# A change to a kernel

A Trainium2 kernel in raw Bass. Each change is traced through the code before it is run; then its result is given, and at the end why.

## The inputs

From the reference program:

~~~python
D_MODEL = 2048
BATCH = 1
SEQ = 256
DEPTH = 1
MLA_HEADS = 8
MLA_Q_RANK = 512
MLA_KV_RANK = 256
MLA_NOPE = 128
MLA_ROPE = 64
MLA_V = 128
ROPE_THETA = 10000.0
Q_BLOCK = 128
GLA_HEADS = 4
GLA_DK = D_MODEL // 2 // GLA_HEADS
GLA_DV = D_MODEL // GLA_HEADS
GLA_GATE_RANK = 16
GLA_TAU = 16.0
GLA_CHUNK = 64
D_FF = 5632
CONV_WIDTH = 3
EPS = 1e-6
IN_SIZES = (MLA_Q_RANK, MLA_KV_RANK, MLA_ROPE,
            GLA_HEADS * GLA_DK, GLA_HEADS * GLA_DK, GLA_HEADS * GLA_DV,
            GLA_GATE_RANK, GLA_HEADS * GLA_DV,
            D_MODEL, D_MODEL)
IN_OFFSETS = tuple(int(v) for v in np.cumsum(IN_SIZES)[:-1])
D_IN = int(sum(IN_SIZES))
kernel_name = 'hybrid_mla_gla_convffn_block'
_drawn_inputs = setup_inputs
def setup_inputs(seed: int = 0) -> dict:
    key = jax.random.key(seed)
    ks = jax.random.split(key, 24)
    def dense(k, shape):
        return jax.random.normal(k, (DEPTH,) + shape, jnp.float32) * (shape[0] ** -0.5)
    def gain(k, n):
        return 1.0 + 0.02 * jax.random.normal(k, (DEPTH, n), jnp.float32)
    def bias(k, n):
        return 0.01 * jax.random.normal(k, (DEPTH, n), jnp.float32)
    return {
        'x': jax.random.normal(ks[0], (BATCH, SEQ, D_MODEL), jnp.float32),
        'c': jax.random.normal(ks[1], (BATCH, D_MODEL), jnp.float32),
        'positions': jnp.broadcast_to(jnp.arange(SEQ, dtype=jnp.int32), (BATCH, SEQ)),
        'w_ada': dense(ks[2], (D_MODEL, 6 * D_MODEL)),
        'b_ada': bias(ks[3], 6 * D_MODEL),
        'g_pre_mix': gain(ks[4], D_MODEL),
        'w_in': dense(ks[5], (D_MODEL, D_IN)),
        'g_q_lat': gain(ks[6], MLA_Q_RANK),
        'w_q_up': dense(ks[7], (MLA_Q_RANK, MLA_HEADS * (MLA_NOPE + MLA_ROPE))),
        'g_kv_lat': gain(ks[8], MLA_KV_RANK),
        'w_kv_up': dense(ks[9], (MLA_KV_RANK, MLA_HEADS * (MLA_NOPE + MLA_V))),
        'w_gla_gate_up': dense(ks[10], (GLA_GATE_RANK, GLA_HEADS * GLA_DK)),
        'b_gla_gate': bias(ks[11], GLA_HEADS * GLA_DK),
        'g_gla_out': gain(ks[12], GLA_DV),
        'w_branch_a': dense(ks[13], (MLA_HEADS * MLA_V, D_MODEL)),
        'w_branch_b': dense(ks[14], (GLA_HEADS * GLA_DV, D_MODEL)),
        'w_mix_out': dense(ks[15], (D_MODEL, D_MODEL)),
        'g_post_mix': gain(ks[16], D_MODEL),
        'g_pre_ffn': gain(ks[17], D_MODEL),
        'w_ffn_up': dense(ks[18], (D_MODEL, 2 * D_FF)),
        'conv_w': jax.random.normal(ks[19], (DEPTH, CONV_WIDTH, 2 * D_FF), jnp.float32) * (CONV_WIDTH ** -0.5),
        'conv_b': bias(ks[20], 2 * D_FF),
        'w_ffn_down': dense(ks[21], (D_FF, D_MODEL)),
        'g_post_ffn': gain(ks[22], D_MODEL),
    }
def setup_inputs(seed=0):
    import zlib
    import numpy as np
    out = dict(_drawn_inputs(seed))
    spreads = {}
    factors = {'g_q_lat': 8.0,
     'g_kv_lat': 8.0,
     'b_gla_gate': 8.0,
     'g_gla_out': 27.17,
     'g_post_mix': 5.118,
     'g_pre_ffn': 13.495,
     'conv_b': 31.135,
     'g_post_ffn': 22.482}
    for name, (base, spread) in spreads.items():
        noise = np.random.default_rng([zlib.crc32(name.encode()), seed]).standard_normal(out[name].shape)
        drawn = base * np.exp(spread * noise) if base else spread * noise
        out[name] = __import__('jax').numpy.asarray(drawn.astype(out[name].dtype))
    for name, factor in factors.items():
        out[name] = (out[name] * factor).astype(out[name].dtype)
    return out
~~~

## The kernel

This version passes the check below. Parts that the changes do not touch are left out, as marked.

~~~python
from contextlib import ExitStack
import numpy as np
import concourse.bass as bass
from concourse import mybir
P = 128
F32 = mybir.dt.float32
F32R = mybir.dt.float32r
I32 = mybir.dt.int32
U8 = mybir.dt.uint8
ALU = mybir.AluOpType
ACT = mybir.ActivationFunctionType
AX = mybir.AxisListType.X
D = 2048
S = 256
NT = S // P
H = 8
NOPE, ROPE, VD = 128, 64, 128
# ... lines 18 to 22 left out
FF = 5632
KT = D // P
# ... lines 25 to 38 left out
RING = 4
# ... lines 40 to 59 left out
    for i, (kind, g, k0, nu) in enumerate(PASSES):
# ... lines 61 to 72 left out
def at_pair(kind, g=0, k0=None):
# ... lines 74 to 80 left out
LAT = at_pair("qlat", 0, 12)
MLA = at_pair("gk", 1, 8)
GLA = MLA + 11
OUT = MLA + 21
ROWS = OUT + 24
# ... lines 86 to 88 left out
BANKS = 4
GATE_BANKS = (7, 4)
def ada_schedule():
# ... lines 92 to 94 left out
    for k in range(32, MLA):
        n[k] = 0 if k == LAT + 1 else 1
    for k in list(range(MLA, GLA)) + list(range(OUT, OUT + 8)):
        n[k] = 2
    for k in range(OUT + 8, ROWS):
        n[k] = 1
    for k in range(ROWS + 1, at_pair("mix") + 8):
        n[k] = 0 if PASSES[PAIRS[k][0]][0] == "bb" and PAIRS[k][1] == 3 else 1
    assert [sum(n[:31]), sum(n[31:GLA]), sum(n[GLA:ROWS]), sum(n[ROWS:])] == [48, 32, 32, 32]
# ... lines 104 to 117 left out
def constants():
    ident = np.eye(P, dtype=np.float32)
    rot = np.zeros((P, P), np.float32)
    for b in (0, ROPE):
        for m in range(ROPE // 2):
            rot[b + m + ROPE // 2, b + m] = -1.0
            rot[b + m, b + m + ROPE // 2] = 1.0
    q, k = np.arange(P)[:, None], np.arange(P)[None, :]
    causal = np.where(k <= q, 0.0, -1e30).astype(np.float32)
    inv = 1.0 / (np.float32(THETA) ** (np.arange(0, ROPE, 2, dtype=np.float32) / np.float32(ROPE)))
    inv = np.tile(inv.astype(np.float32), 4)[:, None]
    return np.ascontiguousarray(np.concatenate([ident, rot, causal, inv], axis=1))
def build(nc, ap, out):
# ... lines 131 to 133 left out
    with ctx:
        def sb(name, shape, dt):
            return ctx.enter_context(nc.sbuf_tensor(name, shape, dt))
        def sem(name):
            return ctx.enter_context(nc.semaphore(name))
# ... lines 139 to 141 left out
        acc = sb("acc", [P, D], F32)
# ... lines 143 to 148 left out
        cos_t = sb("cos_t", [P, S], F32)
        sin_t = sb("sin_t", [P, S], F32)
        vec = sb("vec", [P, V_END], F32)
        c_act = sb("c_act", [P, KT], F32)
        mod = sb("mod", [P, 6, KT], F32)
# ... lines 154 to 165 stand in the diff
        ada = at(0, "ada", [P, RING, AC], F32, 16)
        hid_f = at(0, "hid_f", [P, 2, 2, S], F32, 4)
# ... lines 168 to 174 stand in the diff
        v_gla = at(B + 64, "v_gla", [P, NT, GH * DV], F32, 16)
        q_gla = at(B + 80, "q_gla", [P, 8, S], F32, 8)
        k_gla = at(B + 88, "k_gla", [P, 8, S], F32, 8)
        x_tok = at(B + 48, "x_tok", [P, NT, D], F32, 16)
        xn_tok = at(B + 64, "xn_tok", [P, NT, D], F32, 16)
        xn_t = at(B + 96, "xn_t", [P, KT, S], F32, 16)
        h_f = at(B + 112, "h_f", [P, 4, S], F32, 4)
        junk = at(B + 80, "junk", [P, D], F32, 8)
# ... lines 183 to 194 left out
        q_rope_in = at(B + 128, "q_rope_in", [P, 4, S], F32, 4)
        rope_tmp = at(B + 44, "rope_tmp", [P, 2, S], F32, 2)
        lat_r = at(B + 46, "lat_r", [P, 2, S], F32, 2)
        q_nope = at(B + 96, "q_nope", [P, H, S], F32, 8)
# ... lines 199 to 205 stand in the diff
        k_rope_in, lr_t = rope_lr[:, 0], rope_lr[:, 1]
        soft = at(B + 136, "soft", [P, 3, 8], F32, 1)
        w_gate = at(B + 96, "w_gate", [P, GH * DK], F32, 4)
        pre = at(B + 96, "pre", [P, 8, S], F32, 8)
# ... lines 210 to 215 left out
        o_gla = at(B + 96, "o_gla", [P, KT, S], F32, 16)
        o_sq = at(B + 112, "o_sq", [P, 4, S], F32, 4)
        o_r = at(B + 128, "o_r", [P, GH, S], F32, 4)
# ... lines 219 to 234 stand in the diff
        junk_f = at(5, "junk_f", [P, UC], F32, 2)
        ps = ctx.enter_context(nc.psum_tensor("ps", [P, 8, UC], F32))
        x_loaded, rows_loaded, const_loaded = [sem("x_loaded0"), sem("x_loaded1")], sem("rows_loaded"), sem("const_loaded")
# ... lines 238 to 243 left out
        first_loaded = [sem(f"first_loaded{a}") for a in range(KT)]
# ... lines 245 to 252 left out
        mod_ready, mod_psum = sem("mod_ready"), sem("mod_psum")
        dve_step, act_step, pool_step = sem("dve_step"), sem("act_step"), sem("pool_step")
        setup_done = sem("setup_done")
        rows_t, vec_ready, c_ready = sem("rows_t"), sem("vec_ready"), sem("c_ready")
        ssq_x, rms_x, norm_x, xt_psum, xt_copied = (sem("ssq_x"), sem("rms_x"), sem("norm_x"), sem("xt_psum"),
                                                    sem("xt_copied"))
        recip_x, attn_zero, flip_ready = sem("recip_x"), sem("attn_zero"), sem("flip_ready")
        pre_ready, og_folded, half_used, first_used = sem("pre_ready"), sem("og_folded"), sem("half_used"), sem("first_used")
        h_ready, h_hi, h_lo = sem("h_ready"), sem("h_hi"), sem("h_lo")
        angle_ready, table_ready = sem("angle_ready"), sem("table_ready")
        lat_squared, lat_summed, lat_rms, lat_normed, lat_hi, lat_lo = (
            sem("lat_squared"), sem("lat_summed"), sem("lat_rms"), sem("lat_normed"), sem("lat_hi"), sem("lat_lo"))
        rot_ready, rope_done = sem("rot_ready"), sem("rope_done")
        scores_ready, max_ready, exp_done, probs_ready = (sem("scores_ready"), sem("max_ready"), sem("exp_done"),
# ... lines 267 to 278 left out
        rms_y, x1_ready, ssq_1, sum_1, rms_1, recip_1, norm_0, norm_1, x1t_psum, h2_ready, h2_hi, h2_lo = (
            sem("rms_y"), sem("x1_ready"), sem("ssq_1"), sem("sum_1"), sem("rms_1"), sem("recip_1"), sem("norm_0"),
            sem("norm_1"), sem("x1t_psum"),
            sem("h2_ready"), sem("h2_hi"), sem("h2_lo"))
# ... lines 283 to 289 left out
        def ada_count(a):
            return 16 * (a // RING + 1 - KT // RING)
# ... lines 292 to 298 left out
        def spread(col, like):
            return col.to_broadcast(list(like.shape))
# ... lines 301 to 310 left out
        def _(sp):
# ... lines 312 to 317 left out
            qv = w_q_up.rearrange("(k p) (h e) -> p k h e", p=P, e=NOPE + ROPE)
            kvv = w_kv_up.rearrange("(k p) (h e) -> p k h e", p=P, e=NOPE + VD)
            def load_parts(kind, g, n, kt, r):
                if kind == "misc":
                    rs = w_in[kt * P:(kt + 2) * P, :].rearrange("(k p) n -> p k n", p=P)
                    sp.dma_start(raw[:, r, :, 0:320], rs[:, :, C_KV:C_KV + 320]).then_inc(raw_loaded[r], 16)
                    sp.dma_start(raw[:, r, :, 320:384], rs[:, :, C_KR:C_KR + ROPE]).then_inc(raw_loaded[r], 16)
                    sp.dma_start(raw[:, r, :, 384:512], rs[:, :, C_LR:C_LR + P]).then_inc(raw_loaded[r], 16)
                for k in range(2 if kind in ("qup", "kup", "vup") else 0):
# ... lines 327 to 329 left out
                    elif kind == "qup":
                        dst = raw[:, r, k, :].rearrange("p (h e) -> p h e", h=H)
                        src = qv[:, 2 * n + k, :, NOPE:NOPE + ROPE]
# ... lines 333 to 360 left out
            def load_ada(a):
                r = a % RING
                loaded = ada_loaded[r]
                if a < KT + RING:
                    sp.wait_ge(half_used, 14 + 2 * (a - KT + 1))
# ... lines 366 to 387 left out
            for k in range(FFN):
# ... lines 389 to 395 left out
                if k == MOD_3 + 4:
                    sp.wait_ge(acc_zero, 1)
                    sp.dma_start(acc[0:1, :], b_ada[0:1, 2 * D:3 * D]).then_inc(bias_loaded, 16)
                if k == OUT + 10:
                    sp.wait_ge(og_psum, 8)
                    sp.dma_start(gpost_m[:], g_post_mix[0:1, :].to_broadcast([P, D])).then_inc(post_loaded, 16)
# ... lines 402 to 405 left out
            with sp.Fori(0, FF // UC) as g:
                for part in range(2):
                    for j in range(8):
                        load_unit(u0 + 16 * g + 8 * part + j, (u0 + j) % RING,
                                  two_kt(w_ffn_up, 256 * j, part * FF + UC * g))
            k0, t0 = at_pair("down"), first_tile("down")
            for n in range(4):
                for j in range(22):
                    u = 2 * k0 + 22 * n + j
                    load_unit(u, u % RING, two_kt(w_ffn_down, 256 * j, UC * n))
                    if n == 0 and j == RING:
                        sp.wait_ge(tile_ready, t0)
                        sp.dma_start(gpost_f[:], g_post_ffn[0:1, :].to_broadcast([P, D])).then_inc(post_f_loaded, 16)
# ... lines 419 to 423 left out
        def _(pe):
            mm = nc.tensor.matmul
            def tile_free(t, seed=None):
                if seed is not None:
                    pe.wait_ge(seeded, seed + 1)
                elif not isinstance(t, int) or t >= 4:
                    pe.wait_ge(tile_empty, t - 3)
            def pace(still, bank):
                mm(ps[:, bank, 0:64], still[:, 1, 0, 0:P], still[:, 0, 0, 0:64], start=True, stop=True)
            def first_unit(u):
                s, i, half = u % RING, u % FIRST_PASSES, u // FIRST_PASSES
                blocks = [(b, f, k) for b in range(2) for f in range(2) for k in range(2)]
                def product(b, f, k, w, part, start=False, stop=False):
                    return mm(ps[:, 2 * i + b, f * S:(f + 1) * S], w[:, s, k, (2 * b + f) * P:(2 * b + f + 1) * P],
# ... lines 438 to 454 left out
            def busy(n, bank):
                for _ in range(n):
                    mm(ps[:, bank, 0:P], ident, ident, start=True, stop=True)
            def feature_pair(u, t0, kt0, first, last, moving, slot, seed=None, moving_ready=None, bank0=None, paced=False,
                             side=None):
# ... lines 460 to 462 left out
                bank0 = t0 % BANKS if bank0 is None else bank0
                for b in range(2):
                    if first:
                        tile_free(t0 + b, None if seed is None else seed + b)
                        if paced and b == 0:
# ... lines 468 to 473 stand in the diff
                        for j in range(2):
                            s = (slot + j) % RING
                            for k in range(2):
                                kt = kt0 + 2 * j + k
                                opens = first and seed is None and f == 0 and j == 0 and k == 0
                                stop = last and j == 1 and k == 1
                                mm(o, w_hi[:, s, k, cols], moving[:, kt, 0], start=opens, stop=False,
                                   skip_group_check=True)
                                mm(o, w_hi[:, s, k, cols], moving[:, kt, 1], start=False, stop=False,
                                   skip_group_check=True)
                                ins = mm(o, w_lo[:, s, k, cols], moving[:, kt, 0], start=False, stop=stop,
# ... lines 485 to 489 left out
            def token_pair(u, t0, kt0, first, last, still, slot, seed=None, still_lo=None, still_at=0, bank0=None):
# ... lines 491 to 493 left out
                bank0 = t0 % BANKS if bank0 is None else bank0
                for t in range(NT):
                    if first:
                        tile_free(t0 + t, None if seed is None else seed + t)
                    o = ps[:, bank0 + t, :]
                    for j in range(2):
                        s = (slot + j) % RING
                        for k in range(2):
                            kt = kt0 + 2 * j + k
                            tok = slice(t * P, (t + 1) * P)
                            opens = first and seed is None and j == 0 and k == 0
                            mm(o, still[:, kt, 0, tok], w_hi[:, s, k, :], start=opens, stop=False, skip_group_check=True)
                            mm(o, still[:, kt, 0, tok], w_lo[:, s, k, :], start=False, stop=False, skip_group_check=True)
                            ins = mm(o, still[:, kt, 1, tok], w_hi[:, s, k, :], start=False,
# ... lines 508 to 512 left out
            def kup(u, t0):
                pe.wait_ge(lo_done, u + 2)
                for n in range(8):
                    f, s = n % 4, (u + n // 4) % RING
                    if n % 2 == 0:
                        tile_free(t0 + n // 2)
                    o = ps[:, (t0 + n // 2) % BANKS, (n % 2) * S:(n % 2 + 1) * S]
                    for k in range(2):
                        cols = slice(f * P, (f + 1) * P)
                        mm(o, w_hi[:, s, k, cols], lat_s[:, k, 0], start=n % 2 == 0 and k == 0, stop=False,
                           skip_group_check=True)
                        mm(o, w_hi[:, s, k, cols], lat_s[:, k, 1], start=False, stop=False, skip_group_check=True)
                        ins = mm(o, w_lo[:, s, k, cols], lat_s[:, k, 0], start=False, stop=k == 1, skip_group_check=True)
                    if n % 2 == 1:
                        ins.then_inc(tile_ready, 1)
            def vup(u, t0):
                pe.wait_ge(lo_done, u + 2)
                for n in range(4):
                    half, t = n // 2, n % 2
                    s = (u + half) % RING
                    tile_free(t0 + n)
                    tok = slice(t * P, (t + 1) * P)
                    o = ps[:, (t0 + n) % BANKS, :]
                    for k in range(2):
                        mm(o, lat_s[:, k, 0, tok], w_hi[:, s, k, :], start=k == 0, stop=False)
                        mm(o, lat_s[:, k, 0, tok], w_lo[:, s, k, :], start=False, stop=False)
                        ins = mm(o, lat_s[:, k, 1, tok], w_hi[:, s, k, :], start=False, stop=k == 1)
# ... lines 540 to 543 left out
            def half_columns(q, half, opens=True):
                for j in range(4):
                    c0 = (q % 2) * AC + half * UC + j * P
                    ins = mm(column(half, j), acc[:, c0:c0 + P], ones[:, 0:1], start=opens, stop=True,
                             skip_group_check=True)
                ins.then_inc(mod_psum, 1)
            def tensor_ada(a, opens):
                pe.wait_ge(first_loaded[a], 16)
                half = a // 8
                for k in range(2):
                    kt = 2 * (a % 8) + k
                    for j in range(4):
                        mm(column(half, j), ada_slot(a)[:, k * UC + j * P:k * UC + (j + 1) * P], c_act[:, kt:kt + 1],
                           start=opens and k == 0 and j == 0, stop=False, skip_group_check=True)
            def first_columns(q):
                pe.wait_ge(ada_used, KT * (q + 1))
# ... lines 560 to 562 left out
            def mod_columns(n, used):
                pe.wait_ge(ada_used, used)
                pe.wait_ge(mod_ready, n + 4)
                for i in range(KT):
                    ins = mm(ps[:, 4, i:i + 1], acc[:, i * P:(i + 1) * P], ones[:, 0:1], start=True, stop=True)
                ins.then_inc(mod_psum, 1)
            def gate_rows(used):
                pe.wait_ge(ada_used, used)
                for b in range(4):
                    cols = slice(b * UC, (b + 1) * UC)
                    ins = mm(ps[:, 4 + b, :], ones[:], acc[:, cols], start=True, stop=True)
                ins.then_inc(gate_row, 1)
            def lat_sums():
                pe.wait_ge(lat_squared, 1)
                pe.wait_ge(mod_ready, 8)
                for n, (f0, nf) in enumerate(((0, 2), (2, 4))):
                    for i in range(nf):
                        ins = mm(ps[:, 4, n * S:(n + 1) * S], ones[:], lat_sq[:, f0 + i, :], start=i == 0,
                                 stop=i == nf - 1)
                ins.then_inc(lat_summed, 1)
            def rope_rotate():
                pe.wait_ge(tile_empty, first_tile("kup"))
                pe.wait_ge(lat_rms, 2)
                for i in range(4):
                    mm(ps[:, 4 + i // 2, (i % 2) * S:(i % 2 + 1) * S], rot[:], q_rope_in[:, i, :], start=True, stop=True)
# ... lines 588 to 603 stand in the diff
                if h:
                    pe.wait_ge(pt_copied, h)
                for i in range(3):
                    ins = nc.tensor.transpose(ps[:, 5, i * P:(i + 1) * P], probs[:, h % 3, i * P:(i + 1) * P], ident[:])
                ins.then_inc(pt_ready, 1)
            def context(h):
# ... lines 610 to 614 left out
                hv = slice(h * VD, (h + 1) * VD)
                mm(ps[:, 6, 0:S], v_mla[:, 0, hv], probs_t[:, h % 2, 0:S], start=True, stop=False)
                mm(ps[:, 6, P:S], v_mla[:, 1, hv], probs_t[:, h % 2, S:3 * P], start=False, stop=True)\
                    .then_inc(ctx_ready, 1)
            def gate_preact(n):
# ... lines 620 to 624 left out
                for i in range(4):
                    ft = 4 * n + i
                    ins = mm(ps[:, GATE_BANKS[i // 2], (i % 2) * S:(i % 2 + 1) * S], w_gate[0:GR, ft * P:(ft + 1) * P],
                             lr_t[0:GR, :], start=True, stop=True)
                ins.then_inc(gate_psum, 1)
            def level(lv):
# ... lines 631 to 640 left out
                for t in range(NT if lv == 0 else 1):
                    for hd in range(GH):
                        for i in range(2):
                            d = 2 * hd + i
                            if lv == 0:
                                keys = slice(t * P, (t + 1) * P)
                                bank, lhs, rhs = 6 + t, k_gla[:, d, keys], q_gla[:, d, keys]
# ... lines 648 to 651 left out
                            ins = mm(ps[:, bank, hd * P:(hd + 1) * P], lhs, rhs, start=i == 0, stop=i == 1)
                ins.then_inc(level_ready, 1)
            def flip_second():
# ... lines 655 to 657 left out
                ins.then_inc(flip_ready, 1)
            def gla_out(pr):
                if pr < 2:
                    pe.wait_ge(level_taken, LEVELS + 1)
                    pe.wait_ge(tile_empty, START[PAIRS[at_pair("og", 0, 8)][0]][0])
                else:
                    pe.wait_ge(og_copied, pr - 1)
                for i in range(2):
                    ft = 2 * pr + i
                    hd = ft // 4
                    fv = slice(ft * P, (ft + 1) * P)
                    o = ps[:, 6 + pr % 2, i * S:(i + 1) * S]
                    mm(o, v_gla[:, 0, fv], attn0[:, hd, :], start=True, stop=False)
                    ins = mm(ps[:, 6 + pr % 2, i * S + P:(i + 1) * S], v_gla[:, 1, fv], attn1[:, hd, :], start=False,
                             stop=True)
                ins.then_inc(og_psum, 1)
            def gla_norm_sum(hd):
# ... lines 675 to 677 left out
                mm(ps[:, 4 + hd // 2, (hd % 2) * S:(hd % 2 + 1) * S], ones[:], o_sq[:, 0, :], start=True, stop=True)\
# ... lines 679 to 693 left out
            pe.wait_ge(setup_done, 2)
# ... lines 695 to 709 left out
            pe.wait_ge(ada_used, KT)
# ... lines 711 to 721 left out
            for k in range(FIRST_PASSES, FFN):
# ... lines 723 to 740 left out
                elif kind == "mix":
                    token_pair(u, t0, kt0, first, last, merged, slot, None, merged_lo, 2 * m + 2)
                elif kind in ("ba", "bb"):
# ... lines 744 to 750 stand in the diff
                if k == LAT + 1:
                    lat_sums()
                if k == MLA - 2:
# ... lines 754 to 771 left out
                n = k - OUT
# ... lines 773 to 779 left out
                if k == ROWS:
# ... lines 781 to 796 left out
                for q in range(4):
                    kt, t = 2 * b + q // 2, q % 2
                    ins = nc.tensor.transpose(ps[:, b, q * P:(q + 1) * P], xn1[:, t, kt * P:(kt + 1) * P], ident[:])
                ins.then_inc(x1t_psum, 1)
# ... lines 801 to 811 stand in the diff
                for n in range(2):
                    for m in range(11):
                        token_pair(u0 + 44 * g + 22 * n + 2 * m, t0 + 4 * g + 2 * n, 4 * m, m == 0, m == 10, hid,
                                   (u0 + 22 * n + 2 * m) % RING, None, hid_lo, 2 * m + 3, (t0 + 2 * n) % BANKS)
        @block.scalar
        def _(act):
# ... lines 818 to 834 left out
            def split_at(u0, j, t0, p0, nu=8, nt=2, g=None, per=8):
# ... lines 836 to 839 left out
                free = ((pairs_used, p0 + (j - 2) // 2 + 1) if j < nu else (tile_ready, t0 + nt) if j < nu + 2
                        else (pairs_used, p0 + nu // 2 + (j - nu - 2) // 2))
# ... lines 842 to 844 left out
            def as_tile(t, dst):
                bank = t if t < 2 * FIRST_PASSES else t % BANKS
                return two_tiles(bank) if len(dst.shape) == 3 else ps[:, bank, :]
# ... lines 848 to 853 left out
            def home(kind, g, b):
# ... lines 855 to 862 left out
                buf = {"gq": q_gla, "gk": k_gla, "og": og, "ga": gate_a, "gb": gate_b, "qup": q_nope}[kind]
# ... lines 864 to 876 left out
            A(c_act[:], vec[:, V_C:V_C + KT], ACT.Silu).then_inc(c_ready, 1)
# ... lines 878 to 882 left out
            act.wait_ge(setup_done, 2)
            A(stat[:, 2:4], stat[:, 0:2], ACT.Sqrt, bias=eps_t[:], scale=1.0 / D).then_inc(rms_x, 1)
            act.wait_ge(recip_x, 1)
# ... lines 886 to 900 left out
            def lat_square():
                act.wait_ge(tile_empty, START[PAIRS[LAT][0]][0] + 2)
# ... lines 903 to 967 left out
            for k in range(FFN):
# ... lines 969 to 1015 left out
                if k == 10:
                    act.wait_ge(angle_ready, 1)
                    A(cos_t[:], red[:, 0], ACT.Sin).then_inc(table_ready, 1)
# ... lines 1019 to 1047 left out
                if n == 11:
                    act.wait_ge(tile_empty, first_tile("ga"))
                    A(og[:], og[:], ACT.Silu).then_inc(og_silu, 1)
# ... lines 1051 to 1060 left out
                if kind == "bb" and last and g == 3:
                    nc.scalar.preload_act_table(ACT.Sqrt)
                    act.wait_ge(tile_empty, first_tile("mix"))
                    act.wait_ge(merged_lo, KT // 2)
            act.wait_ge(sum_y, 1)
            A(stat[:, 18:20], stat[:, 16:18], ACT.Sqrt, bias=eps_t[:], scale=1.0 / D).then_inc(rms_y, 1)
# ... lines 1067 to 1076 left out
            A(stat[:, 6:8], stat[:, 4:6], ACT.Sqrt, bias=eps_t[:], scale=1.0 / D).then_inc(rms_1, 1)
# ... lines 1078 to 1082 left out
            for b in range(0, 8, 2):
# ... lines 1084 to 1098 left out
                if b == 2:
                    act.wait_ge(acc_zero, 2)
                    nc.scalar.dma_start(acc[0:1, :], b_ada[0:1, 5 * D:6 * D]).then_inc(bias_loaded, 16)
# ... lines 1102 to 1104 left out
            def ffn_group(g, with_ada):
# ... lines 1106 to 1123 left out
                def hidden_hi(b):
                    act.wait_ge(hid_ready, 2 * g + b + 2)
                    A(hid[:, bass.ds(4 * g + 2 * b, 2), 0], hid_f[:, b], ACT.Copy).then_inc(hid_hi, 1)
# ... lines 1127 to 1181 left out
        def _(dve):
            V = nc.vector
            own = Steps(dve, dve_step)
            def chain(ins):
                own.mark(ins)
                own.wait()
# ... lines 1188 to 1208 left out
            def half_ada(a):
# ... lines 1210 to 1213 left out
                for k in range(2):
# ... lines 1215 to 1220 left out
                    if a == 15 and k == 1:
                        ins.then_inc(ada_used, KT)
                    else:
                        ins.then_inc(half_used, 1)
            def ada_unit(a, slot, kt, half, loaded):
# ... lines 1226 to 1228 left out
                if isinstance(kt, int) and kt == 0 and a // ADA_BLOCK != 3:
                    ins = V.tensor_scalar(part, ada[:, slot], c_act[:, 0:1], None, ALU.mult)
                else:
                    ins = V.scalar_tensor_tensor(part, ada[:, slot], c_act[:, bass.ds(kt, 1)], part, ALU.mult, ALU.add)
# ... lines 1233 to 1235 left out
            def angles(step):
                round_c = 12582912.0
                if step == 0:
                    dve.wait_ge(const_loaded, 16)
                    dve.wait_ge(pos_loaded, 16)
                    chain(V.tensor_copy(pos_f[:], pos_i[:]))
                    chain(V.tensor_scalar(ang[:], pos_f[:], inv_freq[:, 0:1], None, ALU.mult))
                elif step == 1:
                    V.tensor_scalar(turn[:, 0], ang[:], float(0.5 / np.pi), 0.25, ALU.mult, ALU.add)
                    chain(V.tensor_scalar(turn[:, 1], ang[:], float(0.5 / np.pi), None, ALU.mult))
                    chain(V.tensor_scalar(turn[:], turn[:], round_c, None, ALU.add))
                    chain(V.tensor_scalar(turn[:], turn[:], -round_c, None, ALU.add))
                    for n in range(2):
                        own.mark(V.scalar_tensor_tensor(red[:, n], turn[:, n], -6.28125, ang[:], ALU.mult, ALU.add))
                    own.wait()
                else:
                    for part in (-0.0019350051879882812, -3.019916050561733e-07):
                        chain(V.scalar_tensor_tensor(red[:], turn[:], part, red[:], ALU.mult, ALU.add))
                    chain(V.tensor_scalar(red[:, 0], red[:, 0], float(np.pi / 2), None, ALU.add))
                    V.tensor_scalar(red[:], red[:], 3.1415925, -3.1415925, ALU.min, ALU.max).then_inc(angle_ready, 1)
            dve.wait_ge(c_ready, 1)
            def take_first_mod(q, half):
                dve.wait_ge(mod_psum, 2 * q + half + 1)
                c0 = 4 * q + 2 * half
                for n in range(2):
                    own.mark(V.tensor_tensor(mod[:, n, c0:c0 + 2], ps[:, 6 + half, 4 * n + 2 * half:4 * n + 2 * half + 2],
                                             vec[:, V_BADA + n * KT + c0:V_BADA + n * KT + c0 + 2], ALU.add))
                own.wait()
                V.scalar_tensor_tensor(mod[:, 1, c0:c0 + 2], mod[:, 1, c0:c0 + 2], 1.0,
                                       vec[:, V_GPRE + c0:V_GPRE + c0 + 2], ALU.add, ALU.mult).then_inc(mod_ready, 1)
                dve.wait_ge(mod_ready, 2 * q + half + 1)
            def input_f(q, half):
                dve.wait_ge(xt_copied, 8)
                for i in range(2 * half, 2 * half + 2):
                    kt = 4 * q + i
                    ins = V.tensor_scalar(h_f[:, i], xn_t[:, kt], mod[:, 1, kt:kt + 1], mod[:, 0, kt:kt + 1],
                                          ALU.mult, ALU.add)
                ins.then_inc(h_ready, 1)
            def input_lo(q, half):
                dve.wait_ge(h_hi, 2 * q + half + 1)
                dve.wait_ge(h_ready, 2 * q + half + 1)
                kts = slice(4 * q + 2 * half, 4 * q + 2 * half + 2)
                V.tensor_tensor(ht[:, kts, 1], h_f[:, 2 * half:2 * half + 2], ht[:, kts, 0].bitcast(F32), ALU.subtract)\
                    .then_inc(h_lo, 1)
            def take_mod(n, dst, base):
                dve.wait_ge(mod_psum, n + 5)
                return V.tensor_tensor(mod[:, dst], ps[:, 4, 0:KT], vec[:, base:base + KT], ALU.add)
            def lat_scale(n):
                dve.wait_ge(lat_rms, n + 1)
                chain(V.reciprocal(lat_r[:, 1 - n], lat_r[:, 1 - n]))
                for i in range(0 if n else 2, 2 if n else 6):
                    gain = V_GKV + i if i < 2 else V_GQ + i - 2
                    ins = V.scalar_tensor_tensor(lat[:, i], lat[:, i], vec[:, gain:gain + 1], lat_r[:, 1 - n], ALU.mult,
                                                 ALU.mult)
                ins.then_inc(lat_normed, 1)
            def lat_low(n):
                dve.wait_ge(lat_hi, n + 1)
                rows = slice(0, 2) if n else slice(2, 6)
                V.tensor_tensor(lat_s[:, rows, 1], lat[:, rows], lat_s[:, rows, 0].bitcast(F32), ALU.subtract)\
                    .then_inc(lat_lo, 1)
            def rope():
                dve.wait_ge(table_ready, 2)
                dve.wait_ge(rot_ready, 1)
                for i in range(4):
                    V.tensor_tensor(rope_tmp[:, i % 2], ps[:, 4 + i // 2, (i % 2) * S:(i % 2 + 1) * S], sin_t[:], ALU.mult)
# ... lines 1301 to 1308 stand in the diff
                    dve.wait_ge(pt_ready, h - 2)
                k = h % 3
                def diagonal(v):
                    return v.rearrange("p (a b) -> p a b", b=2 * P)[:, :, 0:P]
                V.tensor_copy(probs[:, k, P:2 * P], ps[:, 4, P:2 * P])
                bias = causal[:].rearrange("p (o n) -> p o n", o=1).to_broadcast([P, 2, P])
                chain(V.tensor_tensor(diagonal(probs[:, k]), diagonal(ps[:, 4]), bias, ALU.add))
                V.tensor_reduce(soft[:, k, 0:1], probs[:, k, 0:P], AX, ALU.max)
                chain(V.tensor_reduce(soft[:, k, 1:2], probs[:, k, P:3 * P], AX, ALU.max))
                V.tensor_scalar(soft[:, k, 0:2], soft[:, k, 0:2], -MLA_SCALE, None, ALU.mult).then_inc(max_ready, 1)
            def normalise(h):
                dve.wait_ge(exp_done, 2 * h + 2)
                k = h % 3
                chain(V.reciprocal(soft[:, k, 4:6], soft[:, k, 2:4]))
                V.tensor_scalar(probs[:, k, 0:P], probs[:, k, 0:P], soft[:, k, 4:5], None, ALU.mult)
                V.tensor_scalar(probs[:, k, P:3 * P], probs[:, k, P:3 * P], soft[:, k, 5:6], None, ALU.mult)\
# ... lines 1325 to 1328 left out
            def gate_bias(n):
                dve.wait_ge(gate_psum, n + 1)
                for i in range(4):
                    ft = 4 * n + i
                    V.tensor_scalar(suf[:, ft], ps[:, GATE_BANKS[i // 2], (i % 2) * S:(i % 2 + 1) * S],
                                    vec[:, V_BGLA + ft:V_BGLA + ft + 1], None, ALU.add).then_inc(gate_pre, 1)
# ... lines 1335 to 1338 left out
            def first_scale(part):
# ... lines 1340 to 1342 left out
                V.tensor_tensor(q, q, halves(dec, 1)[part], ALU.mult).then_inc(scaled, 1)
            def widen(lv):
# ... lines 1345 to 1349 left out
                V.tensor_tensor(q, q, spread(first, q), ALU.mult).then_inc(scaled, 1)
                V.tensor_tensor(k, k, spread(second, k), ALU.mult).then_inc(scaled, 1)
            def join_blocks(lv):
                first, second = (v[:, :, 0:1] for v in halves(dec, 1 << (lv - 2)))
                dve.wait_ge(scaled, scaled_at(lv))
                V.tensor_tensor(first, first, second, ALU.mult).then_inc(scaled, 1)
            def select(lv):
# ... lines 1357 to 1360 left out
                if lv == 0:
                    dve.wait_ge(attn_zero, 2)
                    V.copy_predicated(attn0[:, :, 0:P], m, by_head(6))
                    V.copy_predicated(attn1[:], m, by_head(7)).then_inc(level_taken, 1)
                elif lv < LEVELS - 1:
                    dve.wait_ge(attn_zero, 3)
                    V.copy_predicated(attn_c[:], m, by_head(6 + lv % 2)).then_inc(level_taken, 1)
                else:
                    V.tensor_copy(attn0[:, :, P:S], by_head(6)).then_inc(level_taken, 1)
                    dve.wait_ge(flip_ready, 1)
# ... lines 1371 to 1388 left out
            def og_fold(hd):
                dve.wait_ge(og_squared, hd + 1)
                V.tensor_tensor(o_sq[:, 0:2], o_sq[:, 0:2], o_sq[:, 2:4], ALU.add).then_inc(og_folded, 1)
                dve.wait_ge(og_folded, 2 * hd + 1)
                V.tensor_tensor(o_sq[:, 0], o_sq[:, 0], o_sq[:, 1], ALU.add).then_inc(og_folded, 1)
# ... lines 1394 to 1400 left out
            for a in range(8):
                if a == 1:
                    dve.wait_ge(rms_x, 1)
                    V.reciprocal(stat[:, 2:4], stat[:, 2:4]).then_inc(recip_x, 1)
# ... lines 1405 to 1419 left out
            for k in range(FFN):
# ... lines 1421 to 1484 left out
                if k == MOD_3:
                    take_mod(4, 3, V_BADA + 3 * KT).then_inc(mod_ready, 1)
# ... lines 1487 to 1497 left out
                if kind == "ba" and last:
                    for b in range(2):
                        dve.wait_ge(tile_ready, t0 + b + 1)
                        dst = gate_a[:, 4 * g + 2 * b:4 * g + 2 * b + 2]
                        V.tensor_tensor(dst, two_tiles((t0 + b) % BANKS), dst, ALU.mult).then_inc(tile_empty, 1)
# ... lines 1503 to 1508 left out
                if kind == "bb" and last:
                    for b in range(2):
# ... lines 1511 to 1515 left out
                        V.tensor_tensor(gate_b[:, kts], gate_b[:, kts], gate_a[:, kts], ALU.add).then_inc(merged_ready, 1)
# ... lines 1517 to 1525 left out
            for n in range(4):
                t, cols = n // 2, slice(n % 2 * AC, n % 2 * AC + AC)
                V.scalar_tensor_tensor(x1[:, t, cols], x1[:, t, cols], stat[:, 18 + t:19 + t], x_again[:, t, cols], ALU.mult,
                                       ALU.add).then_inc(x1_ready, 1)
# ... lines 1530 to 1534 left out
            V.tensor_reduce(stat[:, 4:6], stat[:, 24:28].rearrange("p (t n) -> p t n", t=2), AX, ALU.add).then_inc(sum_1, 1)
# ... lines 1536 to 1538 left out
            for c, t in ((0, 0), (1, 0), (2, 0), (3, 0), (3, 1)):
                cols = slice(c * UC, (c + 1) * UC)
                V.tensor_scalar(xn1[:, t, cols], x1[:, t, cols], stat[:, 6 + t:7 + t], None, ALU.mult).then_inc(norm_0, 1)
            dve.wait_ge(mod_ready, 10)
            for b in range(1, 8, 2):
# ... lines 1544 to 1550 left out
                for q in (b - 1, b):
                    dve.wait_ge(h2_hi, q + 1)
                    ks = slice(2 * q, 2 * q + 2)
                    V.tensor_tensor(h2t[:, ks, 1], h2_f[:, ks], h2t[:, ks, 0].bitcast(F32), ALU.subtract)\
                        .then_inc(h2_lo, 1)
# ... lines 1556 to 1570 left out
            def ffn_group(g, with_ada):
# ... lines 1572 to 1596 left out
                def hidden_lo(b):
                    dve.wait_ge(hid_hi, 2 * g + b + 1)
                    kts = bass.ds(4 * g + 2 * b, 2)
                    V.tensor_tensor(hid[:, kts, 1], hid_f[:, b], hid[:, kts, 0].bitcast(F32), ALU.subtract)\
# ... lines 1601 to 1627 left out
            with dve.Fori(0, 8) as g:
                ffn_group(g, True)
            with dve.Fori(8, FF // UC) as g:
                ffn_group(g, False)
            own.n = n0 + 8 * (FF // UC)
            u0, t0 = 2 * at_pair("down"), first_tile("down")
            def finish(t):
                dve.wait_ge(rms_f, t + 1)
                chain(V.reciprocal(stat[:, 22 + t:23 + t], stat[:, 22 + t:23 + t]))
                dve.wait_ge(tile_empty, t0 + 7 + t)
                for part_t, c0, nc0 in OUT_PARTS:
                    if part_t == t:
                        part = f_tok[:, t, c0:c0 + nc0]
                        V.scalar_tensor_tensor(part, part, stat[:, 22 + t:23 + t], x1[:, t, c0:c0 + nc0], ALU.mult, ALU.add)\
                            .then_inc(out_ready, 1)
            for g in range(2):
                for n in range(2):
# ... lines 1645 to 1650 left out
                    for t in range(NT):
                        m, bank = 2 * n + t, (t0 + 2 * n + t) % BANKS
# ... lines 1653 to 1656 left out
                        cols = slice((2 * g + n) * UC, (2 * g + n + 1) * UC)
                        if g and n:
                            V.tensor_reduce(stat[:, 20 + t:21 + t], stat[:, 8 + 4 * t:12 + 4 * t], AX, ALU.add)\
                                .then_inc(sum_f, 1)
                        V.tensor_tensor(f_tok[:, t, cols], ps[:, bank, :], gg_f[:, cols], ALU.mult)\
                            .then_inc(tile_empty, 1)
                        if g and n:
                            finish(t)
        @block.gpsimd
# ... lines 1666 to 1671 stand in the diff
            pool.wait_ge(dec_ready, 2)
            nc.gpsimd.memset(attn_c[:], 0.0).then_inc(attn_zero, 1)
            pool.wait_ge(mod_psum, 9)
            nc.gpsimd.memset(acc[:], 0.0).then_inc(acc_zero, 1)
            pool.wait_ge(mod_psum, 10)
            nc.gpsimd.memset(acc[:], 0.0).then_inc(acc_zero, 1)
def vector_rows(inputs):
    names = ("b_ada", "c", "g_pre_mix", "g_q_lat", "g_kv_lat", "b_gla_gate", "g_gla_out", "g_pre_ffn", "conv_b", None, "conv_w")
    parts = [np.zeros((V_CW - V_CB) * P - 2 * FF, np.float32) if n is None else np.asarray(inputs[n]).reshape(-1)
# ... lines 1681 to 1684 left out
def interleaved(w_ada):
    w = np.asarray(w_ada)
    first = w[..., :2 * D].reshape(1, D, 2, 2 * D // UC, UC // 2).swapaxes(2, 3).reshape(1, D, 2 * D)
    return np.ascontiguousarray(np.concatenate([first, w[..., 2 * D:]], axis=-1))
def kernel(**inputs):
# ... lines 1690 to 1700 left out
    for n, a in arrays.items():
        t = nc.dram_tensor(n, a.shape, mybir.dt.from_np(a.dtype), kind="ExternalInput").ap()
        args.append(t[0] if n[3:].startswith("w_") else t)
    out = nc.dram_tensor("out", (1, S, D), F32, kind="ExternalOutput").ap()
# ... lines 1705 to 1707 left out
~~~

## The check

Each version is built for the chip and then run in the instruction-level simulator with its race detector on. The run must end, and the outputs must be finite and agree with the reference within bounds. A version can fail by a data race, a semaphore race, a deadlock, NaN or inf, wrong values, a read of memory that it has not written, or a refusal by the build. The simulator fills memory that was never written with NaN and refuses most reads of bytes that still belong to an earlier tile.

## Change 1, to the kernel above

~~~diff
--- before.py
+++ after.py
@@ -154,12 +154,12 @@
         eps_t = sb("eps_t", [P, 1], F32)
         stat = sb("stat", [P, 32], F32)
         cap_kb = 139 * 1024
-        def at(kb, name, shape, dt, size_kb):
+        def at(kb, name, shape, dt, size_kb, shift=0):
             words = 1
             for n in shape[1:]:
                 words *= n
             assert words * 4 <= size_kb * 1024 and (kb + size_kb) * 1024 <= cap_kb, name
-            with nc.sbuf_tensor(name + "_before", [P, max(kb, 0) * 256 + 8], F32):
+            with nc.sbuf_tensor(name + "_before", [P, max(kb, 0) * 256 + 8 + shift // 4], F32):
                 with nc.sbuf_tensor(name, shape, dt) as t:
                     pass
             return t
@@ -168,7 +168,7 @@
         conv_a = at(4, "conv_a", [P, 4, S], F32, 4)
         conv_v = at(8, "conv_v", [P, 4, S], F32, 4)
         B = 16
-        cap_kb = (B + 137) * 1024
+        cap_kb = (B + 139) * 1024
         ht = at(B + 0, "ht", [P, KT, 2, S], F32R, 32)
         ot = at(B + 32, "ot", [P, H, 2, S], F32R, 16)
         og = at(B + 48, "og", [P, KT, S], F32, 16)
@@ -199,7 +199,7 @@
         k_nope = at(B + 104, "k_nope", [P, H, S], F32, 8)
         v_mla = at(B + 112, "v_mla", [P, NT, H * VD], F32, 8)
         q_rope = at(B + 120, "q_rope", [P, 4, S], F32, 4)
-        k_rope = at(B + 124, "k_rope", [P, S], F32, 1)
+        k_rope = at(B + 137, "k_rope", [P, 2, S], F32, 2)
         probs = at(B + 125, "probs", [P, 3, 4 * P], F32, 6)
         probs_t = at(B + 131, "probs_t", [P, 2, 3 * P], F32, 3)
         rope_lr = at(B + 134, "rope_lr", [P, 2, S], F32, 2)
@@ -219,16 +219,16 @@
         og_s = at(B + 0, "og_s", [P, KT, 2, S], F32R, 32)
         gate_a = at(B + 80, "gate_a", [P, KT, S], F32, 16)
         gate_b = at(B + 112, "gate_b", [P, KT, S], F32, 16)
-        merged = at(B + 32, "merged", [P, KT, 2, S], F32R, 32)
-        gg_m = at(B + 64, "gg_m", [P, D], F32, 8)
+        merged = at(B + 32, "merged", [P, KT, 2, S], F32R, 32, 320)
         gpost_m = at(B + 72, "gpost_m", [P, D], F32, 8)
+        gg_m = gpost_m
         x_again = at(B + 96, "x_again", [P, NT, D], F32, 16)
         x1 = at(B + 121, "x1", [P, NT, D], F32, 16)
         xn1 = at(B + 80, "xn1", [P, NT, D], F32, 16)
         h2_f = at(B + 32, "h2_f", [P, KT, S], F32, 16)
         junk_m = at(B + 112, "junk_m", [P, D], F32, 8)
         h2t = at(B + 0, "h2t", [P, KT, 2, S], F32R, 32)
-        hid = at(B + 32, "hid", [P, FF // P, 2, S], F32R, 88)
+        hid = at(B + 32, "hid", [P, FF // P, 2, S], F32R, 88, 320)
         f_tok = at(B + 0, "f_tok", [P, NT, D], F32, 16)
         gg_f = at(B + 16, "gg_f", [P, D], F32, 8)
         gpost_f = at(B + 24, "gpost_f", [P, D], F32, 8)
@@ -468,6 +468,8 @@
                             pace(moving, bank0)
                     for f in range(2):
                         if side is not None and b == 0 and f == 1:
+                            if side < BANKS:
+                                tile_free(t0 + 1)
                             pace(moving, side)
                         o = ps[:, bank0 + b, f * S:(f + 1) * S]
                         cols = slice((2 * b + f) * P, (2 * b + f + 1) * P)
@@ -588,16 +590,16 @@
                 mm(ps[:, 6, 0:S], rot[:], k_rope_in[:], start=True, stop=True).then_inc(rot_ready, 1)
             def scores(h):
                 if h == 0:
+                    pe.wait_ge(setup_done, 4)
                     pe.wait_ge(rope_done, 5)
                     pe.wait_ge(tile_empty, first_tile("vup"))
                 else:
                     pe.wait_ge(max_ready, h)
-                p0 = ROPE * (h % 2)
                 for t in range(NT):
                     o = ps[:, 4, t * P:t * P + (t + 1) * P]
                     tok, keys = slice(t * P, (t + 1) * P), slice(0, (t + 1) * P)
                     mm(o, q_nope[:, h, tok], k_nope[:, h, keys], start=True, stop=False)
-                    ins = mm(o, q_rope[p0:p0 + ROPE, h // 2, tok], k_rope[p0:p0 + ROPE, keys], start=False, stop=True)
+                    ins = mm(o, q_rope[:, h // 2, tok], k_rope[:, h % 2, keys], start=False, stop=True)
                 ins.then_inc(scores_ready, 1)
             def transpose_probs(h):
                 pe.wait_ge(probs_ready, h + 1)
@@ -744,7 +746,8 @@
                     feature_pair(u, t0, kt0, first, last, ot if kind == "ba" else og_s, slot, None,
                                  og_lo if kind == "bb" else None, None, True)
                 else:
-                    side = 5 if k in (12, 22, 32) or kind == "og" and k < LAT and g == 0 else None
+                    side = (5 if k in (12, 22, 32, OUT - 8, OUT + 2) or kind == "og" and k < LAT and g == 0
+                            else 7 if k == OUT + 10 else (t0 + 1) % BANKS if k == ROWS + 1 else None)
                     feature_pair(u, t0, kt0, first, last, ht, slot, SEEDS[i], h_lo, None, kind in ("ga", "gb"), side)
                 if k in (11, 21, 31):
                     first_columns((k - 1) // 10)
@@ -801,11 +804,15 @@
             pe.wait_ge(h2_hi, 1)
             pe.wait_ge(h2_ready, 1)
             u0, t0, s0 = 2 * FFN, first_tile("ffn"), 2 * FFN % RING
-            with pe.Fori(0, 11) as g:
+            def ffn_group(g, side):
                 for part in range(2):
                     for m in range(4):
                         feature_pair(u0 + 16 * g + 8 * part + 2 * m, t0 + 4 * g + 2 * part, 4 * m, m == 0, m == 3, h2t,
-                                     (s0 + 2 * m) % RING, None, h2_lo, (t0 + 2 * part) % BANKS, part == 1)
+                                     (s0 + 2 * m) % RING, None, h2_lo, (t0 + 2 * part) % BANKS, part == 1,
+                                     side if part == 0 and m == 0 else None)
+            ffn_group(0, (t0 + 1) % BANKS)
+            with pe.Fori(1, 11) as g:
+                ffn_group(g, None)
             gate_rows(6 * ADA_BLOCK)
             u0, t0 = 2 * at_pair("down"), first_tile("down")
             with pe.Fori(0, 2) as g:
@@ -1301,8 +1308,11 @@
                     chain(V.tensor_tensor(q_rope[:, i], q_rope_in[:, i], cos_t[:], ALU.mult))
                     V.tensor_tensor(q_rope[:, i], q_rope[:, i], rope_tmp[:, i % 2], ALU.add).then_inc(rope_done, 1)
                 V.tensor_tensor(rope_tmp[:, 0], ps[:, 6, 0:S], sin_t[:], ALU.mult)
-                chain(V.tensor_tensor(k_rope[:], k_rope_in[:], cos_t[:], ALU.mult))
-                V.tensor_tensor(k_rope[:], k_rope[:], rope_tmp[:, 0], ALU.add).then_inc(rope_done, 1)
+                chain(V.tensor_tensor(k_rope_in, k_rope_in, cos_t[:], ALU.mult))
+                for n in range(2):
+                    part = slice(n * ROPE, (n + 1) * ROPE)
+                    ins = V.tensor_tensor(k_rope[part, n], k_rope_in[part], rope_tmp[part, 0], ALU.add)
+                ins.then_inc(rope_done, 1)
             def mask_and_max(h):
                 dve.wait_ge(scores_ready, h + 1)
                 if h >= 3:
@@ -1666,6 +1676,8 @@
         def _(pool):
             nc.gpsimd.memset(eps_t[:], EPS).then_inc(setup_done, 1)
             nc.gpsimd.memset(ones[:], 1.0).then_inc(setup_done, 1)
+            for n in range(2):
+                nc.gpsimd.memset(k_rope[(1 - n) * ROPE:(2 - n) * ROPE, n], 0.0).then_inc(setup_done, 1)
             pool.wait_ge(gate_psum, 2)
             nc.gpsimd.memset(attn0[:], 0.0).then_inc(attn_zero, 1)
             nc.gpsimd.memset(attn1[:], 0.0).then_inc(attn_zero, 1)
~~~

### Trace

1. Hunks in order.
- `at` gains `shift`, which pads the `_before` tensor by `shift // 4` words.
- `cap_kb` goes from B+137 to B+139.
- `k_rope` moves from B+124 (1 KiB) to B+137, shape `[P, 2, S]`, 2 KiB.
- `merged` and `hid` get shift 320; `gg_m` becomes an alias of `gpost_m` at B+72.
- `feature_pair`: `tile_free(t0 + 1)` before the side `pace` when `side < BANKS`.
- `scores`: new `pe.wait_ge(setup_done, 4)`; the rope matmul uses 128 partitions of `q_rope` and `k_rope[:, h % 2, keys]`.
- `side`: bank 5 at OUT-8 and OUT+2, bank 7 at OUT+10, bank `(t0 + 1) % BANKS` at ROWS+1.
- TensorE ffn loop: group 0 peeled with a side bank, `Fori(1, 11)` for the rest.
- `rope`: in-place multiply on `k_rope_in`, two 64-partition adds into `k_rope`.
- GpSimd: two memsets of `k_rope` halves, each incrementing `setup_done`.

2. `setup_done`: the increments. All come from GpSimd as printed:
`memset(eps_t[:], EPS).then_inc(setup_done, 1)`,
`memset(ones[:], 1.0).then_inc(setup_done, 1)`,
then for n=0 `memset(k_rope[64:128, 0], 0.0)` and for n=1 `memset(k_rope[0:64, 1], 0.0)`, each +1. The total goes from 2 to 4. No wait stands between any of the four; the first pool wait is `pool.wait_ge(gate_psum, 2)` after them.

3. `setup_done`: the waits. `pe.wait_ge(setup_done, 2)` and `act.wait_ge(setup_done, 2)` are unchanged. ScalarE follows its wait with `A(stat[:, 2:4], ..., bias=eps_t[:], ...)`; TensorE reads `ones` in `half_columns` and later. Before the change, 2 was the total, so the value 2 meant both memsets had finished. The new wait for 4 is again the total, so `scores(0)` is safely behind both zero fills.

4. Can the value 2 now be reached without `eps_t` and `ones` complete? The Trainium skill, GPSIMD Engine Reference, states that consecutive Pool instructions are no barrier between the Q7 cores: each core starts the next instruction once its own share is done, and an instruction completes when all eight cores have signalled. Its PSUM page calls the GpSimd queue strict FIFO, and every core, idle or not, reports for every instruction. Each core takes the memsets in order, so instruction 3 cannot collect all eight reports before each core has passed instructions 1 and 2. By that reading increments of one compute engine arrive in order, and the count 2 belongs to `eps_t` and `ones`. The kernel depends on the same in-order counting elsewhere: `attn_zero` is waited at 2 in `select(0)` while a third pool memset also increments it, though there a `pool.wait_ge(dec_ready, 2)` separates them. Here nothing separates increments 2 and 3, so the semaphore may pass 2 on its way to 4 before a waiter looks; a `>=` wait is still met correctly. The suspicion is lowered, not removed: write completion across cores with different partition ranges is the soft point.

5. `k_rope` location. B+137 KiB to B+139 KiB, that is 153 to 155 KiB plus the 32-byte pad. Neighbours: `soft` at B+136 claims 1 KiB and uses 3·8·4 = 96 bytes; `x1` at B+121 with 16 KiB ends exactly at B+137; `rope_lr` ends at B+136. The old cap was B+137, so no earlier B-based tensor reaches these bytes, and the early memsets overwrite nothing live. The total of SBUF cannot be formed, since the fixed `sb` allocations are left out; the assert holds with (137+2) = 139.

6. Who writes `k_rope` before `scores` reads it? GpSimd writes partitions 64–127 of plane 0 and 0–63 of plane 1. VectorE writes `k_rope[0:64, 0]` and `k_rope[64:128, 1]`. The four regions are disjoint and cover all. TensorE waits `setup_done` 4 and `rope_done` 5; the fifth `rope_done` increment sits on the last add, behind the n=0 add on the same in-order queue. For h=0, plane 0 has zeros below partition 64's boundary on the odd head's rows, so head 1's q rows contribute nothing; h=7 uses `q_rope[:, 3]`, plane 1, rows 64–127 live. The sums match the old slices.

7. The `rope` adds. `chain` waits on the in-place multiply, which follows the `rope_tmp[:, 0]` write. Both SBUF inputs of each add start at the same partition (0, then 64). Is the in-place write to `k_rope_in` ordered after TensorE's read in `rope_rotate`? `dve.wait_ge(rot_ready, 1)` closes it, as that increment is on the matmul that reads `k_rope_in`.

8. Shift of `merged`. It spans B+32 KiB+320 to B+64 KiB+320 bytes. The overrun hit the old `gg_m` at B+64, now removed. It also covers the first 320 bytes of `v_gla`, last read by `gla_out`; `merged` is written in the "bb" passes, after `og_psum` reaches 8 and behind the og chain. `x_tok`/`xn_tok` are long dead. The lines that write `merged` are left out.

9. Shift of `hid`. It ends at B+120 KiB+320; `x1` starts at B+121, and it stays clear by 704 bytes. The start at B+32 KiB+320 is above `h2t` and `gpost_f`, both ending at B+32.

10. `gg_m = gpost_m`. The product of the gate row and `gpost_m` becomes an in-place elementwise write over the DMA's data, loaded under `post_loaded`. The lines that form and read `gg_m` are left out.

11. Side banks below BANKS. At ROWS+1 and ffn group 0, `tile_free(t0 + 1)` waits `tile_empty >= t0 - 2`, the same wait that b=1 makes next; at ROWS+1 it shows the bank evacuated, and at ffn group 0 `pe.wait_ge(h2_ready, 1)` does. `pace` writes `ps[:, bank, 0:64]` with `start=True`; in a first pair without seed, b=1 opens with `opens` true at f=0, j=0, k=0, which clears the bank's bits and overwrites columns 0–255; f=1 then overwrites cleared columns. For ffn group 0, m=0 gives `first` true and seed None. For ROWS+1, is it a first pair? `ada_schedule` treats ROWS as a boundary, OUT+10 is given bank 7, and the pair table is left out; if it were not first, partial sums would be lost. The `h2_lo` wait on `moving` precedes b=0's matmuls, so `pace` reads written data.

12. Side banks 5 and 7. k=OUT-8 = MLA+13 = GLA+2 lies after attention, where bank 5 held `transpose_probs` output. OUT+2 comes before `gla_norm_sum` uses bank 5 for hd 2 and 3. OUT+10 on bank 7 follows `gla_out(7)`, which writes bank 6+1 = 7 and whose copy is signalled by `og_copied`. Is that copy done before the pace at OUT+10? The SP load at OUT+10 waits only `og_psum` 8, which shows `gla_out(7)` near OUT+7 to OUT+9. The TensorE lines after `n = k - OUT` are left out; `gla_norm_sum(3)` depends through `og_squared` and `og_folded` on that copy, and its place relative to OUT+10 is not printed.

13. Peeled loop. g=0 static, g=1..10 dynamic: eleven groups, unchanged `tile_ready` counts. `tile_free` with an integer `t0 + 1 >= 4` waits as before.

14. Weighing. No printed line shows a fault certain on every schedule. The semaphore count in step 4 holds by in-order completion on GpSimd. The riskiest new accesses are the `pace` writes to banks 5 and 7, whose guards are unprinted, and the new read of `k_rope`, closed by `pe.wait_ge(setup_done, 4)` with `pe.wait_ge(rope_done, 5)`. The forecast is a pass, with a semaphore race on `setup_done` and a PSUM race as the main alternatives.

Verdict before the run: it passes the check (chance of passing: 57 in 100).

### Result

The version failed with a data race.

~~~text
RaceCondition: Serialization hazard (Pool instruction with Q7 core 4 writing SBUF partitions 64-79 then Pool instruction with Q7 core 0 writing SBUF partitions 64-79): the earlier instruction is Pool instruction #6 and engine Pool is only synchronized with Pool instructions through #4 when the current instruction issues; two Q7 cores both reading, or both writing, the same 16 SBUF partitions at the same time can corrupt data and hang the Pool engine (seen on trn2 hardware). Make the Pool engine wait for the earlier instruction's completion before it issues the current one.
Earlier instruction:
I-14044 :  PL Memset out=[dt.float32@ones_set:[[128, 128], [1, 128]]] mode=Const constant=1065353216  update:S[setup_done]++1
Current instruction:
I-14045 :  PL Memset out=[dt.float32@k_rope_set+32768:[[512, 64], [1, 256]]] mode=Const constant=0  update:S[setup_done]++1
~~~

## Trying a fix

Pool instruction #6, `memset(ones[:], 1.0)`, covers 128 partitions, so Q7 core 4 writes partitions 64-79. The next one, `memset(k_rope[(1 - n) * ROPE:(2 - n) * ROPE, n], 0.0)` at n = 0, starts at partition 64. Cores are counted from that start, so core 0 writes 64-79. Pool has synchronized only through #4: nothing holds core 0 until core 4 is done. Step 4 weighed increment order, not this overlap. The change's half-height fills set it off, so Pool must wait for `setup_done` 2 first. The same slip may lie ahead: `memset(attn0[:], 0.0)` presumably returns 64-79 to core 4, and `gate_psum` 2 is not shown to follow the fills. Pool therefore waits for 4 after them. Waiting keeps the zero layout; one full fill would need a new VectorE wait.

~~~diff
--- before.py
+++ after.py
@@ -1677,6 +1677,8 @@
             nc.gpsimd.memset(eps_t[:], EPS).then_inc(setup_done, 1)
             nc.gpsimd.memset(ones[:], 1.0).then_inc(setup_done, 1)
+            pool.wait_ge(setup_done, 2)
             for n in range(2):
                 nc.gpsimd.memset(k_rope[(1 - n) * ROPE:(2 - n) * ROPE, n], 0.0).then_inc(setup_done, 1)
+            pool.wait_ge(setup_done, 4)
             pool.wait_ge(gate_psum, 2)
             nc.gpsimd.memset(attn0[:], 0.0).then_inc(attn_zero, 1)
~~~

Both waits ask for exact totals that earlier Pool memsets supply, so neither can deadlock. The first also keeps increments 3 and 4 behind the two that `pe` and `act` count at 2. The two half fills use different partitions and need no wait between them. No bytes are added. The remaining risk is a hidden second fault: the `pace` writes to banks 5, 7 and the bank at ROWS+1, or the alias `gg_m = gpost_m`. A pass is more likely. Chance of passing: 80 in 100.

The patched version passed the check.

The pass confirms that the missing Pool wait after `memset(ones[:], 1.0)` was the fault, and that the `pace` writes and `gg_m = gpost_m` hid no second one that the check finds; the patched version was not run on a chip. The patch cures the fault. It gives up the overlap of the `ones` fill with the `k_rope` fills. The second wait, for `setup_done` 4, rests on left-out lines (the declaration of `attn0` and what stands before `gate_preact`'s matmuls), and the patch was not run without it, so its need is not proven.

## Why change 1 failed

The deciding rule comes from the message: two Q7 cores must not both write, or both read, the same 16 partitions unordered, even in different tensors. The Trainium skill, GPSIMD Engine Reference, agrees that consecutive Pool instructions are no barrier between cores. Before the change, `eps_t` and `ones` also followed each other unwaited, but both start at partition 0, so each partition kept one core.

The trace in hindsight. Step 2 noted "No wait stands between any of the four". Step 4 cited the warning that Pool instructions are no barrier, then applied it only to the `setup_done` count. It left "write completion across cores with different partition ranges is the soft point" unfollowed. "No printed line shows a fault certain on every schedule" in step 14 missed that both memsets and the missing wait are printed.

The unchecked assumption was that a Pool write starting at partition 64 uses the same cores as a full-height one.

Step 4 also lets a wait for 2 stand beside increments 3 and 4 because of in-order completion. Such an increment is safe when it is ordered after the wait or after the increments that the wait counted. In the failing version Pool did not wait for the first two, but each core takes the memsets in order and an instruction completes when all eight cores have signalled, so step 14's "holds by in-order completion on GpSimd" stands: the fault was the overlap of the writes, not the count. In the patched version Pool does wait, and the waits for 2 of `pe` and `act` are sound there too.

Step 6 is worded wrongly: the zeros of plane 0 lie on partitions 64–127, not "below partition 64's boundary".

To carry over. When a change adds a GpSimd compute instruction, compare the start partitions of its operands with those of the Pool instructions that may be in flight beside it, before or after it. If two of them both write, or both read, the same partitions from different starts, so that different cores serve them, and no wait or explicit drain orders them, expect a race even when the tensors differ.
